# Two-layer trunk with four attention branches, gated merge and final normalisation

A Trainium2 kernel in Tile, and a series of changes to it. Each change is traced through the code, then its result is given.

The kernel runs two layers over 512 tokens of width 1024, kept transposed as a high and a low part in `hT` so that `mm3` can form near-fp32 products from three matmul passes. Each layer projects with weights streamed through `stage` into `w5` or `y4` tiles, computes four attention branches into `y[0]` to `y[3]`, merges them with tanh gates in `merge_chunks`, and multiplies by `w_out` before the residual and the norm. Attention units are scored in `ps_s` tiles, normalised in `su` tiles (the d branch works in `x4` and `su` tiles), transposed through `ps_t` into `pt` tiles, and summed into one `ps_o` bank per head pair. All tiles come from tagged pools with a fixed number of slots, and the framework derives semaphores from reads and writes. Tiles of one tag are first written in code order, while `tc.high_priority` lets later branches overtake other ready work.

## The inputs

The reference program's inputs, by name, type and shape:

~~~text
x: float32 [1, 512, 1024]
norm_g: float32 [2, 1024]
w_in: float32 [2, 1024, 3564]
mla_q_norm: float32 [2, 192]
mla_w_uq: float32 [2, 192, 384]
mla_kv_norm: float32 [2, 128]
mla_w_ukv: float32 [2, 128, 512]
nsa_pos: float32 [2, 2, 32, 64]
nsa_w1: float32 [2, 2, 2048, 128]
nsa_b1: float32 [2, 2, 128]
nsa_w2: float32 [2, 2, 128, 64]
nsa_b2: float32 [2, 2, 64]
w_branch: float32 [2, 4, 256, 1024]
w_merge: float32 [2, 4, 1024, 1024]
b_merge: float32 [2, 4, 1024]
w_out: float32 [2, 1024, 1024]
final_norm_g: float32 [1024]
~~~

## The kernel

This version passes the check below.

~~~python
import math
from contextlib import ExitStack
import numpy as np
import concourse.bass as bass
import concourse.tile as tile
from concourse import mybir
from concourse._compat import with_exitstack
F32 = mybir.dt.float32
F32R = mybir.dt.float32r
AF = mybir.ActivationFunctionType
OP = mybir.AluOpType
PSUM = bass.MemoryType.PSUM
P = 128
DEPTH, S, D, DIN = 2, 512, 1024, 3564
NT = S // P
KD = D // P
NH, HD = 4, 64
QR, KVR, ROPE = 192, 128, 32
HB = HD + ROPE
NCMP = 31
EPS = 1e-6
BIG = 1e30
SLOPES = [2.0 ** -(i + 1) for i in range(8)]
SLOPES_A, SLOPES_C = SLOPES[0::2], SLOPES[1::2]
COL = {}
_o = 0
for _n, _w in (("a_q", 256), ("a_k", 256), ("a_v", 256), ("a_gate", 256), ("b_cq", QR), ("b_ckv", KVR),
               ("b_kpe", ROPE), ("b_gate", 256), ("c_q", 256), ("c_kc", 64), ("c_vc", 64), ("c_ks", 64),
               ("c_vs", 64), ("c_kw", 64), ("c_vw", 64), ("c_g", 12), ("c_gate", 256), ("d_q", 256),
               ("d_k", 256), ("d_v", 256), ("d_gate", 256)):
    COL[_n] = _o
    _o += _w
assert _o == DIN
NB_W = QR + KVR + ROPE + 64 + 64 + 12
KPE0, VS0 = QR + KVR, QR + KVR + ROPE
WARM = 20
W_SHARE = 5
PV_GROUPS = ((0, 1), (2,), (3,))
N_S4, N_W5, N_TH, N_PT, N_SU, N_S2 = 11, 4, 2, 4, 5, 4
MERGE_REST = ((2, 0), (2, 1), (2, 3), (3, 0), (3, 3), (0, 3), (3, 1), (1, 3), (0, 2), (1, 2), (2, 2), (3, 2))
def shape_constants():
    f = np.float32
    p = np.arange(P)[:, None]
    j = np.arange(S)[None, :]
    d = p + (S - P) - j
    c = (d <= 128).astype(np.float64) + (d % 4 == 0) + (d % 16 == 0)
    ok = (d >= 0) & (c > 0)
    logc = np.log(np.where(ok, c, 1.0))
    tab_a = np.zeros((P, NH, S), f)
    for h in range(NH):
        tab_a[:, h] = np.where(ok, SLOPES_A[h] * d - logc, BIG)
    d1 = p + (S - P) - np.arange(S + 1)[None, :]
    mask_tab = np.where(d1 >= 0, 0.0, BIG).astype(f)
    dist_tab = np.where(d >= 0, d, BIG).astype(f)
    t = np.arange(S).reshape(NT, P).T
    n = np.arange(32)
    dc = t[:, :, None] - (16 * n + 31)
    cmp_tab = np.where((dc >= 0) & (n < NCMP), dc, BIG).astype(f)
    half = ROPE // 2
    inv = f(10000.0) ** (-np.arange(half, dtype=f) / f(half))
    ang = t.astype(f)[:, :, None] * inv.astype(f)
    rope_tab = np.stack([np.cos(ang), np.sin(ang)], 1).astype(f)
    small = np.zeros((P, 128 + 32 + 2), f)
    small[:, :128] = np.eye(P)
    small[:, 128:160] = p % 32 == n[None, :]
    for ch in range(2):
        for h in range(2):
            small[64 * h:64 * h + 64, 160 + ch] = -0.125 / SLOPES_C[2 * ch + h]
    return {"tab_a": tab_a, "mask_tab": mask_tab, "dist_tab": dist_tab, "cmp_tab": cmp_tab, "rope_tab": rope_tab, "small": small}
@with_exitstack
def hybrid_trunk(ctx: ExitStack, tc: tile.TileContext, x, norm_g, w_in, mla_q_norm, mla_w_uq, mla_kv_norm,
                 mla_w_ukv, nsa_pos, nsa_w1, nsa_b1, nsa_w2, nsa_b2, w_branch, w_merge, b_merge, w_out,
                 final_norm_g, tab_a_d, mask_tab_d, dist_tab_d, cmp_tab_d, rope_tab_d, small_d, out):
    nc = tc.nc
    V, A, G, T = nc.vector, nc.scalar, nc.gpsimd, nc.tensor
    const = ctx.enter_context(tc.tile_pool(name="const", bufs=1))
    wp = ctx.enter_context(tc.tile_pool(name="wp", bufs=1))
    sb = ctx.enter_context(tc.tile_pool(name="sb", bufs=1))
    ps = ctx.enter_context(tc.tile_pool(name="ps", bufs=1, space=PSUM))
    dram = ctx.enter_context(tc.tile_pool(name="dram", bufs=1, space=bass.MemoryType.DRAM))
    def pool_copy(o, i):
        G.tensor_scalar(o, i, 1.0, 1.0, op0=OP.mult, op1=OP.mult)
    n_names = [0]
    def mk(pool, shape, dt, tag, bufs):
        n_names[0] += 1
        return pool.tile(list(shape), dt, tag=tag, name=f"{tag}_{n_names[0]}", bufs=bufs)
    def s4(shape, dt=F32):
        return mk(sb, shape, dt, "s4", N_S4)
    def y4(shape, dt=F32):
        return mk(sb, shape, dt, "y4", 8)
    def x4(shape, dt=F32):
        return mk(sb, shape, dt, "x4", 4)
    def s2(shape, dt=F32):
        return mk(sb, shape, dt, "s2", N_S2)
    def th_tile():
        return mk(sb, [P, S], F32, "th", N_TH)
    def unit_tile():
        return mk(sb, [P, S], F32, "su", N_SU)
    def pt_tile():
        return mk(sb, [P, NT, P], F32, "pt", N_PT)
    def w5(shape, dt=F32):
        return mk(wp, shape, dt, "w5", N_W5)
    def stage(shape):
        return mk(wp, shape, F32, "stage", 3)
    def tiny(shape, tag="tiny", bufs=16):
        return mk(sb, shape, F32, tag, bufs)
    def ps_d():
        return mk(ps, [P, 512], F32, "pd", 3)
    def ps_s():
        return mk(ps, [P, 512], F32, "pss", 2)
    def ps_t():
        return mk(ps, [P, 512], F32, "pt", 2)
    def ps_o():
        return mk(ps, [P, 512], F32, "po", 1)
    small = const.tile([P, 162], F32, name="small")
    ident = small[:, :128]
    sel = small[:, 128:160]
    cscale = small[:, 160:162]
    mask_tab = const.tile([P, S + 1], F32, name="mask_tab")
    dist_tab = const.tile([P, S], F32, name="dist_tab")
    cmp_tab = const.tile([P, NT, 32], F32, name="cmp_tab")
    rope_tab = const.tile([P, 2, NT, ROPE // 2], F32, name="rope_tab")
    def load_tables():
        nc.sync.dma_start(rope_tab, rope_tab_d)
        nc.sync.dma_start(mask_tab, mask_tab_d)
        nc.sync.dma_start(dist_tab, dist_tab_d)
        nc.sync.dma_start(cmp_tab, cmp_tab_d)
    x_rows = x.rearrange("b s d -> (b s) d")
    out_rows = out.rearrange("b s d -> (b s) d")
    x_mid = dram.tile([S, D], F32, name="x_mid")
    hT = [const.tile([P, KD, S], F32R, name=f"hT{i}") for i in range(2)]
    def split(hi, lo, src, scale=None):
        if scale is None:
            A.activation(hi, src, AF.Copy)
            V.tensor_tensor(lo, src, hi.bitcast(F32), op=OP.subtract)
        else:
            A.activation(hi, src, AF.Copy, scale=scale)
            V.scalar_tensor_tensor(lo, src, scale, hi.bitcast(F32), op0=OP.mult, op1=OP.subtract)
    def shared_split(hi, lo, src, a):
        split(hi[:, :a], lo[:, :a], src[:, :a])
        pool_copy(hi[:, a:], src[:, a:])
        G.tensor_tensor(lo[:, a:], src[:, a:], hi[:, a:].bitcast(F32), op=OP.subtract)
    def mm3(acc, sh, sl, mh, ml, start, stop):
        T.matmul(acc, sh, mh, start=start, stop=False)
        T.matmul(acc, sh, ml, start=False, stop=False)
        T.matmul(acc, sl, mh, start=False, stop=stop)
    def bcast_rows(ap, n):
        return bass.AP(tensor=ap.tensor, offset=ap.offset, ap=[[0, P], [1, n]])
    half_neg = const.tile([P, 1], F32, name="half_neg")
    G.memset(half_neg, -0.5)
    def inv_sqrt(v, width=1):
        r = tiny([P, width])
        G.tensor_tensor(r, v, half_neg.to_broadcast([P, width]), op=OP.pow)
        return r
    def norm_rstd(parts):
        sq = tiny([P, 4])
        for i, x_ in enumerate(parts):
            A.activation(unit_tile()[:, :x_.shape[1]], x_, AF.Square, scale=D ** -0.5, accum_out=sq[:, i:i + 1])
        for i in range(1, len(parts)):
            G.tensor_scalar(sq[:, i:i + 1], sq[:, i:i + 1], sq[:, i - 1:i], EPS if i == 1 else 0.0,
                            op0=OP.add, op1=OP.add)
        return inv_sqrt(sq[:, len(parts) - 1:len(parts)])
    def norm_tile(xt, g_b, xn):
        r = norm_rstd(xt)
        for i in range(2):
            n_ = xn[:, 512 * i:512 * i + 512]
            V.scalar_tensor_tensor(n_, xt[i], r, g_b[i], op0=OP.mult, op1=OP.mult)
    def to_hT(xn, t):
        for b in range(2):
            pt = (ps_t, ps_s)[b]().rearrange("p (a q) -> p a q", a=4)
            for j in range(4):
                c = 4 * b + j
                T.transpose(pt[:, j, :], xn[:, c * P:(c + 1) * P], ident)
            split(hT[0][:, 4 * b:4 * b + 4, t * P:(t + 1) * P], hT[1][:, 4 * b:4 * b + 4, t * P:(t + 1) * P], pt)
    def wview(w, r0, rows, c0, cols):
        return w[r0:r0 + rows, c0:c0 + cols].rearrange("(k p) c -> p k c", p=P)
    def split_chunk(parts, nk):
        st = stage([P, nk, P])
        for k0, k1, c0, c1, ap in parts:
            nc.sync.dma_start(st[:, k0:k1, c0:c1], ap)
        hi, lo = w5([P, nk, P], F32R), w5([P, nk, P], F32R)
        shared_split(hi, lo, st, W_SHARE)
        return hi, lo
    def in_chunk(l, c0):
        return split_chunk([(0, KD, 0, P, wview(w_in[l], 0, D, c0, P))], KD)
    def proj_T(w, acc):
        hi, lo = w
        for k in range(KD):
            mm3(acc, hi[:, k], lo[:, k], hT[0][:, k], hT[1][:, k], k == 0, k == KD - 1)
    def natural_load(parts, width, q):
        st = stage([P, 2, width])
        for c0, c1, w, wc in parts:
            nc.sync.dma_start(st[:, :, c0:c1], wview(w, q * 256, 256, wc, c1 - c0))
        return st
    def natural_split(st, width, alloc, first=False):
        hi, lo = (alloc([P, 2, width], F32R) for _ in range(2))
        if first:
            shared_split(hi, lo, st, 1)
        else:
            split(hi, lo, st)
        return hi, lo
    def natural_weights(parts, width, mixed=False):
        return [natural_split(natural_load(parts, width, q), width, w5 if mixed and q % 2 else y4)
                for q in range(4)]
    def nb_parts(l):
        return [(0, 352, w_in[l], COL["b_cq"]), (352, 416, w_in[l], COL["c_vs"]), (416, NB_W, w_in[l], COL["c_vw"])]
    def proj_nat(ws, src, t, acc, cols=slice(None)):
        for k in range(KD):
            hi, lo = ws[k // 2]
            tok = slice(t * P, (t + 1) * P)
            mm3(acc, src[0](k)[:, tok], src[1](k)[:, tok], hi[:, k % 2, cols], lo[:, k % 2, cols], k == 0,
                k == KD - 1)
    h_src = (lambda k: hT[0][:, k], lambda k: hT[1][:, k])
    def qk_unit(passes, qt, width):
        s = ps_s()
        for i, (q, k) in enumerate(passes):
            T.matmul(s[:, :width], q[:, qt * P:(qt + 1) * P], k[:, :width], start=i == 0, stop=i == len(passes) - 1)
        return s
    def stacked(q, k, h):
        return (q[:, h], k[0]), (q[:, h], k[1])
    def softmax_unit(s, table, scale, width, gate=None):
        e = unit_tile()
        st = tiny([P, 3], "stat", 12)
        V.tensor_tensor_reduce(e[:, :width], s[:, :width], table, op0=OP.add, op1=OP.min, scale=scale,
                               scalar=3e38, accum_out=st[:, 0:1])
        A.activation(e[:, :width], e[:, :width], AF.Exp, scale=-1.0, bias=st[:, 0:1], accum_out=st[:, 1:2])
        V.reciprocal(st[:, 2:3], st[:, 1:2])
        if gate is None:
            G.tensor_scalar(e[:, :width], e[:, :width], st[:, 2:3], 1.0, op0=OP.mult, op1=OP.mult)
        else:
            G.tensor_scalar(e[:, :width], e[:, :width], st[:, 2:3], gate, op0=OP.mult, op1=OP.mult)
        return e
    def after(first, then, why):
        tc.add_manual_dep(then.ins, first.ins.name, mybir.DependencyInfo(
            mybir.DependencyClass.Sync, mybir.DependencyReason.DATA), reason=why)
    def pv_cluster(units, acc):
        blocks = [(u, kb) for u in units for kb in range(u[1] + 1)]
        n = len(blocks)
        pTs = []
        for h in range(2):
            pt = ps_t().rearrange("p (a q) -> p a q", a=4)
            for i, (u, kb) in enumerate(blocks):
                T.transpose(pt[:, i], u[0][h][:, kb * P:(kb + 1) * P], ident)
            pT = pt_tile()
            ready = A.activation(pT[:, :n], pt[:, :n], AF.Copy)
            pTs.append(pT)
        for i, ((_, qt, v, started, last), kb) in enumerate(blocks):
            for h in range(2):
                pv = T.matmul(acc[64 * h:64 * h + 64, qt * P:(qt + 1) * P], v(h, kb), pTs[h][:, i],
                              start=(kb == 0 and not started), stop=(kb == qt and last), skip_group_check=True)
                if kb == 0:
                    after(ready, pv, "both heads together")
    def finish_pair(acc, g, y, c):
        t = unit_tile()
        done = V.scalar_tensor_tensor(t, acc, 0.5, g[:, c], op0=OP.mult, op1=OP.mult)
        A.activation(y[0][:, c], t, AF.Copy)
        V.tensor_tensor(y[1][:, c], t, y[0][:, c].bitcast(F32), op=OP.subtract)
        return done
    def rope_nat(dst1, dst2, x1, x2, shape, cos, sin):
        a, b = tiny(shape, "rope", 2), tiny(shape, "rope", 2)
        G.tensor_tensor(a, x1, sin, op=OP.mult)
        G.tensor_tensor(b, x2, sin, op=OP.mult)
        G.tensor_tensor(dst1, x1, cos, op=OP.mult)
        G.tensor_tensor(dst2, x2, cos, op=OP.mult)
        G.tensor_tensor(dst1, dst1, b, op=OP.subtract)
        G.tensor_tensor(dst2, dst2, a, op=OP.add)
    posT, bmT = [], []
    def vectors_on_partitions():
        for l in range(DEPTH):
            pos_st, bm_st = s2([32, P]), s2([32, P])
            nc.sync.dma_start(pos_st, nsa_pos[l].rearrange("s (q r) d -> (s q) (r d)", r=2))
            nc.sync.dma_start(bm_st, b_merge[l].rearrange("i (c p) -> (i c) p", p=P))
            posT.append(tiny([P, 32], "posT", 2))
            bmT.append(tiny([P, 32], "bmT", 2))
            pt = ps_t()
            T.transpose(pt[:, :32], pos_st, ident[:32, :32])
            T.transpose(pt[:, 32:64], bm_st, ident[:32, :32])
            V.tensor_copy(posT[l], pt[:, :32])
            A.activation(bmT[l], pt[:, 32:64], AF.Copy, scale=0.5)
    def merge_chunks(l, plan, ys, am, mT):
        for cp, i in plan:
            first = cp not in am
            if first:
                am[cp] = [s4([P, 2, S]), 0]
            acc, am[cp][1] = am[cp][0], am[cp][1] + 1
            last = am[cp][1] == 4
            if last:
                mT[cp] = [(x4 if cp < 2 else s4)([P, 2, S], F32R) for _ in range(2)]
            for j in range(2):
                c = 2 * cp + j
                w = split_chunk([(0, KD, 0, P, wview(w_merge[l, i], 0, D, P * c, P)),
                                 (KD, KD + 2, 0, P, wview(w_branch[l, i], 0, 256, P * c, P))], KD + 2)
                pg = ps_d()
                proj_T(w, pg)
                th = th_tile()
                A.activation(th, pg, AF.Tanh, scale=0.5, bias=bmT[l][:, 8 * i + c:8 * i + c + 1])
                pb = ps_d()
                for k in range(2):
                    mm3(pb, w[0][:, KD + k], w[1][:, KD + k], ys[i][0][:, k], ys[i][1][:, k], k == 0, k == 1)
                if first:
                    V.scalar_tensor_tensor(acc[:, j], th, 1.0, pb, op0=OP.add, op1=OP.mult)
                else:
                    V.scalar_tensor_tensor(th, th, 1.0, pb, op0=OP.add, op1=OP.mult)
                    G.tensor_tensor(acc[:, j], acc[:, j], th, op=OP.add)
                if last:
                    split(mT[cp][0][:, j], mT[cp][1][:, j], acc[:, j], scale=0.5)
    def load_gain(ap):
        g_b = s4([P, 2, 512])
        nc.sync.dma_start(g_b.rearrange("p a c -> p (a c)"), bcast_rows(ap, D))
        return g_b[:, 0], g_b[:, 1]
    x_in, nb_w0 = [], []
    for t in range(NT):
        x_in.append(x4([P, D]))
        for c0 in range(0, D, 512 if t == 0 else D):
            c = slice(c0, c0 + (512 if t == 0 else D))
            nc.sync.dma_start(x_in[t][:, c], x_rows[t * P:(t + 1) * P, c])
        if t == 0:
            nc.sync.dma_start(small, small_d)
            g_b = load_gain(norm_g[0])
        nb_w0.append(natural_split(natural_load(nb_parts(0), NB_W, t), NB_W, y4, first=True))
    warm = mk(sb, [P, S], F32R, "su", N_SU)
    V.memset(warm.bitcast(F32), 0.0)
    for i in range(WARM):
        T.matmul(ps_d(), warm[:, :P], warm, start=True, stop=True)
    for t in range(NT):
        norm_tile((x_in[t][:, :512], x_in[t][:, 512:]), g_b, x_in[t])
        to_hT(x_in[t], t)
    vectors_on_partitions()
    for l in range(DEPTH):
        nb_w = nb_w0 if l == 0 else natural_weights(nb_parts(l), NB_W)
        gain = const.tile([P, QR + KVR], F32, name=f"gain{l}", tag="gain")
        nc.sync.dma_start(gain[:, :QR], bcast_rows(mla_q_norm[l], QR))
        nc.sync.dma_start(gain[:, QR:], bcast_rows(mla_kv_norm[l], KVR))
        nb = []
        cv = sb.tile([P, NT, 140], F32, tag="cv", name=f"cv{l}", bufs=1)
        kpe = sb.tile([P, NT, ROPE], F32, tag="kpe", name=f"kpe{l}", bufs=1)
        for t in range(NT):
            acc = ps_o() if t == 3 else ps_d()
            proj_nat(nb_w, h_src, t, acc[:, :NB_W])
            n_ = s2([P, KPE0])
            A.activation(n_, acc[:, :KPE0], AF.Copy)
            V.tensor_copy(kpe[:, t], acc[:, KPE0:KPE0 + ROPE])
            V.tensor_copy(cv[:, t], acc[:, VS0:NB_W])
            nb.append(n_)
        if l == 0:
            load_tables()
        for t in range(NT):
            sq = tiny([P, 2])
            j_ = unit_tile()
            A.activation(j_[:, :QR], nb[t][:, :QR], AF.Square, scale=(KVR / QR) ** 0.5, accum_out=sq[:, 0:1])
            A.activation(j_[:, QR:KPE0], nb[t][:, QR:], AF.Square, accum_out=sq[:, 1:2])
            G.tensor_scalar(sq, sq, 1.0 / KVR, EPS, op0=OP.mult, op1=OP.add)
            r = inv_sqrt(sq, 2)
            V.scalar_tensor_tensor(nb[t][:, :QR], nb[t][:, :QR], r[:, 0:1], gain[:, :QR], op0=OP.mult, op1=OP.mult)
            V.scalar_tensor_tensor(nb[t][:, QR:], nb[t][:, QR:], r[:, 1:2], gain[:, QR:], op0=OP.mult, op1=OP.mult)
        cq = [x4([HB, 2, S], F32R) for _ in range(2)]
        ckv = x4([P, 2, S], F32R)
        for th in range(2):
            pt = ps_t().rearrange("p (k a q) -> p k a q", k=2, a=2)
            for a in range(2):
                for k in range(2):
                    T.transpose(pt[:HB, k, a], nb[2 * th + a][:, k * HB:(k + 1) * HB], ident)
            tk = slice(2 * th * P, (2 * th + 2) * P)
            split(cq[0][:, :, tk], cq[1][:, :, tk], pt[:HB].rearrange("p k a q -> p k (a q)"))
        pt = ps_t()
        for t in range(NT):
            T.transpose(pt[:, t * P:(t + 1) * P], nb[t][:, QR:], ident)
        split(ckv[:, 0], ckv[:, 1], pt)
        na_w = natural_weights([(0, 256, w_in[l], COL["a_v"]), (256, 512, w_in[l], COL["d_v"])], 512)
        v_ad = [s4([P, NT, 256]) for _ in range(2)]
        for t in range(NT):
            acc = ps_d()
            proj_nat(na_w, h_src, t, acc)
            A.activation(v_ad[0][:, t], acc[:, :256], AF.Copy)
            V.tensor_copy(v_ad[1][:, t], acc[:, 256:])
        st = stage([P, 2, 512])
        nc.sync.dma_start(st[:HB, :, :NH * HB], mla_w_uq[l].rearrange("(k p) c -> p k c", p=HB))
        uq = [w5([HB, 2, NH * HB], F32R) for _ in range(2)]
        split(uq[0], uq[1], st[:HB, :, :NH * HB])
        st = stage([P, 512])
        nc.sync.dma_start(st, mla_w_ukv[l])
        ukv = w5([P, 2, 512], F32R)
        split(ukv[:, 0], ukv[:, 1], st)
        cos = rope_tab[:, 0, :, None, :].to_broadcast([P, NT, 2, ROPE // 2])
        sin = rope_tab[:, 1, :, None, :].to_broadcast([P, NT, 2, ROPE // 2])
        kpe_r = sb.tile([P, NT, ROPE], F32, tag="kpe_r", name=f"kpe_r{l}", bufs=1)
        rope_nat(kpe_r[:, :, :16], kpe_r[:, :, 16:], kpe[:, :, :16], kpe[:, :, 16:], [P, NT, 16],
                 rope_tab[:, 0], rope_tab[:, 1])
        qn = [s4([P, NT, 2, HB]) for _ in range(2)]
        kn = [s4([P, NT, 2, HB]) for _ in range(2)]
        v_b = s4([P, NT, 256])
        for t in range(NT):
            tok = slice(t * P, (t + 1) * P)
            acc = ps_d()
            for k in range(2):
                mm3(acc[:, :NH * HB], cq[0][:, k, tok], cq[1][:, k, tok], uq[0][:, k], uq[1][:, k], k == 0, k == 1)
            a4 = acc[:, :NH * HB].rearrange("p (h c) -> p h c", h=NH)
            for pr in range(2):
                A.activation(qn[pr][:, t], a4[:, 2 * pr:2 * pr + 2], AF.Copy)
            acc = ps_d()
            mm3(acc, ckv[:, 0, tok], ckv[:, 1, tok], ukv[:, 0], ukv[:, 1], True, True)
            a4 = acc.rearrange("p (h c) -> p h c", h=NH)
            for pr in range(2):
                V.tensor_copy(kn[pr][:, t, :, :HD], a4[:, 2 * pr:2 * pr + 2, :HD])
            V.tensor_copy(v_b[:, t].rearrange("p (h c) -> p h c", h=NH), a4[:, :, HD:])
        for pr in range(2):
            pe = qn[pr][:, :, :, HD:]
            rope_nat(pe[:, :, :, :16], pe[:, :, :, 16:], pe[:, :, :, :16], pe[:, :, :, 16:], [P, NT, 2, 16], cos, sin)
            G.tensor_copy(kn[pr][:, :, :, HD:], kpe_r[:, :, None, :].to_broadcast([P, NT, 2, ROPE]))
        def q_chunk(name, c, scale, alloc=s4):
            acc = ps_d()
            proj_T(in_chunk(l, COL[name] + c * P), acc)
            o = alloc([P, 2, S], F32R)
            for h in range(2):
                r, rl = slice(64 * h, 64 * h + 64), slice(64 - 64 * h, 128 - 64 * h)
                sc = scale if isinstance(scale, float) else scale[r]
                A.activation(o[r, h], acc[r], AF.Copy, scale=sc)
                V.scalar_tensor_tensor(o[rl, h], acc[r], sc, o[r, h].bitcast(F32), op0=OP.mult, op1=OP.subtract)
            return o
        def k_chunk(name, c, alloc=s4):
            acc = ps_d()
            proj_T(in_chunk(l, COL[name] + c * P), acc)
            out_ = []
            for h in range(2):
                o = alloc([P, 2, S], F32R)
                r, rd = slice(64 * h, 64 * h + 64), slice(64 - 64 * h, 128 - 64 * h)
                A.activation(o[r, 0], acc[r], AF.Copy)
                V.tensor_tensor(o[r, 1], acc[r], o[r, 0].bitcast(F32), op=OP.subtract)
                pool_copy(o[rd], o[r])
                out_.append((o[:, 0], o[:, 1]))
            return out_
        def gate_chunks(name):
            g = s4([P, 2, S])
            for c in range(2):
                acc = ps_d()
                proj_T(in_chunk(l, COL[name] + c * P), acc)
                th = th_tile()
                A.activation(th, acc, AF.Tanh, scale=0.5)
                V.scalar_tensor_tensor(g[:, c], th, 1.0, acc, op0=OP.add, op1=OP.mult)
            return g
        def new_y():
            return y4([P, 2, S], F32R), y4([P, 2, S], F32R)
        def pair_softmax(passes, vf, acc, tabf):
            for qts in PV_GROUPS:
                units = []
                for qt in qts:
                    w = (qt + 1) * P
                    units.append(([softmax_unit(qk_unit(passes(h), qt, w), tabf(h)[:, S - w:], 1.0, w)
                                   for h in range(2)], qt, vf, False, True))
                pv_cluster(units, acc)
        def compress():
            b1 = tiny([P, 2], "b1", 1)
            nc.sync.dma_start(b1, nsa_b1[l].rearrange("s p -> p s"))
            b2k = tiny([P, 1], "b2k", 1)
            for hf in range(2):
                nc.sync.dma_start(b2k[64 * hf:64 * hf + 64], nsa_b2[l, 0].rearrange("(d o) -> d o", o=1))
            b2v = tiny([P, 64], "b2v", 1)
            nc.sync.dma_start(b2v, bcast_rows(nsa_b2[l, 1], 64))
            w2k = tiny([P, 2, 64], "w2k", 1)
            w2v = tiny([P, 64], "w2v", 1)
            for hf in range(2):
                nc.sync.dma_start(w2k[:, hf], nsa_w2[l, 0])
            nc.sync.dma_start(w2v, nsa_w2[l, 1])
            acc = ps_d()
            proj_T(in_chunk(l, COL["c_kc"]), acc)
            blocks = []
            for s_ in range(2):
                sm = s2([P, 16, 32])
                V.memset(sm[:, :, NCMP:], 0.0)
                tokv = acc[64 * s_:64 * s_ + 64].rearrange("p (n q r) -> p r q n", r=2, q=8)
                for r in range(2):
                    for qh in range(2):
                        src = tokv[:, r, :, qh:qh + NCMP]
                        pos = posT[l][64 * r:64 * r + 64, 16 * s_ + 8 * qh:16 * s_ + 8 * qh + 8, None]
                        V.tensor_tensor(sm[64 * r:64 * r + 64, 8 * qh:8 * qh + 8, :NCMP], src,
                                        pos.to_broadcast([64, 8, NCMP]), op=OP.add)
                blocks.append(sm)
            acc = ps_d()
            proj_T(split_chunk([(0, KD, 0, 64, wview(w_in[l], 0, D, COL["c_ks"], 64)),
                                (0, KD, 64, 128, wview(w_in[l], 0, D, COL["c_kw"], 64))], KD), acc)
            ks, kw = s4([P, 2, S], F32R), s4([P, 2, S], F32R)
            for j, o in ((0, ks), (1, kw)):
                src = acc[64 * j:64 * j + 64]
                split(o[:64, 0], o[:64, 1], src)
                for z in range(2):
                    pool_copy(o[64:, z], o[:64, z])
            hid = tiny([P, 2, 32], "hid", 1)
            acc = ps_d()
            for s_ in range(2):
                for hf in range(2):
                    w1 = stage([P, 8, P])
                    nc.sync.dma_start(w1, nsa_w1[l, s_, 1024 * hf:1024 * hf + 1024].rearrange("(q p) c -> p q c", p=P))
                    for q in range(8 * hf, 8 * hf + 8):
                        g = 32 * (q % 4)
                        T.matmul(acc[g:g + 32, s_ * P:(s_ + 1) * P], blocks[s_][:, q], w1[:, q % 8], start=q < 4,
                                 stop=q >= 12, skip_group_check=True)
            gs = s2([P, 2, P])
            A.activation(gs, acc[:, :2 * P].rearrange("p (s c) -> p s c", s=2), AF.Copy)
            pt = ps_t()
            for s_ in range(2):
                T.matmul(pt[:, 32 * s_:32 * s_ + 32], gs[:, s_], sel, start=True, stop=True)
                V.tensor_scalar(hid[:, s_], pt[:, 32 * s_:32 * s_ + 32], b1[:, s_:s_ + 1], None, op0=OP.add)
            c0 = math.sqrt(2.0 / math.pi)
            u = tiny([P, 64], "gelu", 1)
            hf_ = hid.rearrange("p s n -> p (s n)")
            V.tensor_tensor(u, hf_, hf_, op=OP.mult)
            V.tensor_scalar(u, u, 0.044715, 1.0, op0=OP.mult, op1=OP.add)
            V.tensor_tensor(u, u, hf_, op=OP.mult)
            A.activation(u, u, AF.Tanh, scale=c0)
            V.tensor_scalar(u, u, 0.5, 0.5, op0=OP.mult, op1=OP.add)
            V.tensor_tensor(hf_, u, hf_, op=OP.mult)
            pt = ps_t()
            T.matmul(pt[:, :32], w2k.rearrange("p a d -> p (a d)"), hid[:, 0], start=True, stop=True)
            kc = tiny([P, 32], "kc", 1)
            V.tensor_scalar(kc, pt[:, :32], b2k, None, op0=OP.add)
            hv4 = tiny([P, NH, 32], "hv4", 1)
            V.tensor_copy(hv4, hid[:, 1][:, None, :].to_broadcast([P, NH, 32]))
            pt = ps_t()
            T.matmul(pt[:, :64], hv4.rearrange("p h n -> p (h n)"), w2v, start=True, stop=True)
            vbd = tiny([P, 2, P], "vbd", 1)
            V.memset(vbd, 0.0)
            for h in range(NH):
                V.tensor_tensor(vbd[32 * h:32 * h + 32, h // 2, 64 * (h % 2):64 * (h % 2) + 64],
                                pt[32 * h:32 * h + 32, :64], b2v[32 * h:32 * h + 32], op=OP.add)
            return ks, kw, kc, vbd
        y = {}
        mark = tc.cur_priority
        a_q, a_k, d_q, d_k = [], [], [], []
        am, mT = {}, {}
        gb = gate_chunks("b_gate")
        for c in range(2):
            d_q.append(q_chunk("d_q", c, 0.125))
            d_k.append(k_chunk("d_k", c))
        ga = gate_chunks("a_gate")
        with tc.high_priority(offset=tc.cur_priority - mark):
            y[1] = new_y()
            for pr in range(2):
                qT, kT = [], []
                for src, dst, sc in ((qn[pr], qT, -float(HB) ** -0.5), (kn[pr], kT, None)):
                    for h in range(2):
                        pt = ps_t()
                        for t in range(NT):
                            T.transpose(pt[:HB, t * P:(t + 1) * P], src[:, t, h], ident)
                        o = x4([HB, 2, S], F32R)
                        split(o[:, 0], o[:, 1], pt[:HB], scale=sc)
                        dst.append((o[:, 0], o[:, 1]))
                acc = ps_o()
                pair_softmax(lambda h: ((qT[h][0], kT[h][0]), (qT[h][0], kT[h][1]), (qT[h][1], kT[h][0])),
                             lambda h, kb: v_b[:, kb, (2 * pr + h) * 64:(2 * pr + h + 1) * 64], acc,
                             lambda h: mask_tab[:, :S])
                finish_pair(acc, gb, y[1], pr)
        tab_a = []
        for pr in range(2):
            t_ = x4([P, 2, S])
            nc.sync.dma_start(t_, tab_a_d[:, 2 * pr:2 * pr + 2])
            tab_a.append(t_)
        mark = tc.cur_priority
        for c in range(2):
            a_q.append(q_chunk("a_q", c, -0.125, y4))
            a_k.append(k_chunk("a_k", c, y4))
        with tc.high_priority(offset=tc.cur_priority - mark):
            y[0] = new_y()
            for pr in range(2):
                acc = ps_o()
                pair_softmax(lambda h: stacked(a_q[pr], a_k[pr][h], h),
                             lambda h, kb: v_ad[0][:, kb, (2 * pr + h) * 64:(2 * pr + h + 1) * 64], acc,
                             lambda h: tab_a[pr][:, h])
                finish_pair(acc, ga, y[0], pr)
        mark = tc.cur_priority
        merge_chunks(l, ((0, 1),), y, am, mT)
        gd = gate_chunks("d_gate")
        ks, kw, kc, vbd = compress()
        merge_chunks(l, ((1, 0),), y, am, mT)
        c_q = [q_chunk("c_q", c, cscale[:, c:c + 1]) for c in range(2)]
        cg = tiny([P, NT, 12], "cg", 1)
        A.activation(cg, cv[:, :, 128:], AF.Tanh, scale=0.5)
        V.tensor_scalar(cg, cg, 0.5, 0.5, op0=OP.mult, op1=OP.add)
        cgv = cg.rearrange("p t (h j) -> p t h j", j=3)
        mark_c = tc.cur_priority
        merge_chunks(l, ((1, 1),), y, am, mT)
        gc = gate_chunks("c_gate")
        merge_chunks(l, ((0, 0),), y, am, mT)
        with tc.high_priority(offset=tc.cur_priority - mark):
            y[3] = new_y()
            for pr in range(2):
                ze = [(x4([P, 2, 512]), x4([P, 2, 512]), unit_tile().rearrange("p (h c) -> p h c", h=2)) for _ in range(2)]
                place = ((1, 384, 512), (2, 0, 256), (1, 0, 384), (0, 0, 512))
                def part(i, qt, h):
                    j, c0, c1 = place[qt]
                    return ze[i][j][:, h, c0:c1]
                for qt in (3, 2, 0, 1):
                    w = (qt + 1) * P
                    for h in range(2):
                        s = qk_unit(stacked(d_q[pr], d_k[pr][h], h), qt, w)
                        V.tensor_tensor(part(0, qt, h), s[:, :w], mask_tab[:, S + 1 - w:], op=OP.subtract)
                for j in range(3):
                    V.tensor_scalar(ze[1][j], ze[0][j], 30.0, None, op0=OP.min)
                    ex = A.activation(ze[1][j], ze[1][j], AF.Exp)
                with tc.issue_after(ex.ins):
                    for j in range(3):
                        A.activation(ze[1][j], ze[1][j], AF.Ln, bias=1.0)
                for j in range(3):
                    V.tensor_tensor(ze[1][j], ze[0][j], ze[1][j], op=OP.max)
                    for qt in range(NT):
                        if place[qt][0] == j:
                            for h in range(2):
                                er = part(1, qt, h)[:, ::-1]
                                V.tensor_tensor_scan(er, er, er, 0.0, op0=OP.add, op1=OP.bypass)
                    V.tensor_tensor(ze[0][j], ze[0][j], ze[1][j], op=OP.subtract)
                    A.activation(ze[0][j], ze[0][j], AF.Exp)
                acc = ps_o()
                for qts in ((3,), (2,), (0, 1)):
                    pv_cluster([([part(0, qt, h) for h in range(2)], qt,
                                 lambda h, kb: v_ad[1][:, kb, (2 * pr + h) * 64:(2 * pr + h + 1) * 64], False, True)
                                for qt in qts], acc)
                d_done = finish_pair(acc, gd, y[3], pr)
        with tc.high_priority(offset=tc.cur_priority - mark_c):
            sT = ps_s()
            for h in range(NH):
                T.matmul(sT[32 * h:32 * h + 32], kc, c_q[h // 2][:, h % 2].bitcast(F32), start=True, stop=True,
                         skip_group_check=True)
            sT_ = unit_tile()
            A.activation(sT_, sT, AF.Copy)
            pt = ps_t()
            for t in range(NT):
                T.transpose(pt[:, t * P:(t + 1) * P], sT_[:, t * P:(t + 1) * P], ident)
            ec = unit_tile()
            ecv = ec.rearrange("p (t h n) -> p t h n", t=NT, h=NH)
            V.tensor_tensor(ecv, pt.rearrange("p (t h n) -> p t h n", t=NT, h=NH),
                            cmp_tab[:, :, None, :].to_broadcast([P, NT, NH, 32]), op=OP.add)
            m16 = tiny([P, NH * NT], "m16", 3)
            e16 = ec.rearrange("p (u n) -> p u n", n=32)
            V.tensor_reduce(m16, e16, axis=mybir.AxisListType.X, op=OP.min)
            V.tensor_scalar(m16, m16, 1e29, None, op0=OP.min)
            V.tensor_tensor(e16, e16, m16[:, :, None].to_broadcast([P, NH * NT, 32]), op=OP.subtract)
            for h in range(NH):
                A.activation(ecv[:, :, h], ecv[:, :, h], AF.Exp, scale=-SLOPES_C[h])
            s16 = tiny([P, NH * NT], "m16", 3)
            V.tensor_reduce(s16, e16, axis=mybir.AxisListType.X, op=OP.add)
            V.tensor_scalar(s16, s16, 1e-30, None, op0=OP.max)
            r16 = tiny([P, NH * NT], "m16", 3)
            V.reciprocal(r16, s16)
            V.tensor_tensor(r16.rearrange("p (t h) -> p t h", h=NH), r16.rearrange("p (t h) -> p t h", h=NH),
                            cgv[:, :, :, 0], op=OP.mult)
            V.tensor_tensor(e16, e16, r16[:, :, None].to_broadcast([P, NH * NT, 32]), op=OP.mult)
            pc = ecv
            pt = ps_t()
            for t in range(NT):
                T.transpose(pt[:, t * P:(t + 1) * P], pc[:, t].rearrange("p h n -> p (h n)"), ident)
            pcT = unit_tile()
            A.activation(pcT, pt, AF.Copy)
            y[2] = new_y()
            for pr in range(2):
                acc = ps_o()
                first = T.matmul(acc, vbd[:, pr], pcT, start=True, stop=False, skip_group_check=True)
                if pr == 0:
                    tc.add_manual_dep(first.ins, d_done.ins.name, mybir.DependencyInfo(
                        mybir.DependencyClass.Sync, mybir.DependencyReason.DATA), reason="bank order")
                for qt in range(NT):
                    w = (qt + 1) * P
                    units = []
                    for part, kt in ((1, ks), (2, kw)):
                        es = []
                        for h in range(2):
                            hh = 2 * pr + h
                            s = qk_unit(stacked(c_q[pr], (kt[:, 0], kt[:, 1]), h), qt, w)
                            es.append(softmax_unit(s, dist_tab[:, S - w:], SLOPES_C[hh], w,
                                                   gate=cgv[:, qt, hh, part:part + 1]))
                        units.append((es, qt, lambda h, kb, v0=64 * part - 64: cv[:, kb, v0:v0 + 64], True, part == 2))
                    for us in ([units] if qt < 2 else [units[:1], units[1:]]):
                        pv_cluster(us, acc)
                finish_pair(acc, gc, y[2], pr)
        merge_chunks(l, MERGE_REST, y, am, mT)
        last = l == DEPTH - 1
        xs = []
        for t in range(NT):
            src = (x_rows if l == 0 else x_mid)[t * P:(t + 1) * P]
            xh = [unit_tile(), s2([P, S])]
            for hf in range(2):
                nc.sync.dma_start(xh[hf], src[:, 512 * hf:512 * hf + 512])
            xs.append(xh)
        g_b = load_gain(final_norm_g if last else norm_g[l + 1])
        m_src = (lambda k: mT[k // 2][0][:, k % 2], lambda k: mT[k // 2][1][:, k % 2])
        for hf in range(2):
            ws = natural_weights([(0, 512, w_out[l], 512 * hf)], 512, True)
            for t in range(NT):
                rows = slice(t * P, (t + 1) * P)
                cuts = (0, 256, 512) if last and hf == 1 and t == NT - 1 else (0, 512)
                parts = [xs[t][0]]
                for c0, c1 in zip(cuts, cuts[1:]):
                    acc = ps_d()
                    proj_nat(ws, m_src, t, acc[:, :c1 - c0], slice(c0, c1))
                    xh = xs[t][hf][:, c0:c1]
                    V.tensor_tensor(xh, acc[:, :c1 - c0], xh, op=OP.add)
                    parts.append(xh)
                if hf == 0:
                    continue
                if last:
                    r = norm_rstd(parts)
                    A.activation(xs[t][0], xg[t], AF.Copy, scale=r)
                    V.scalar_tensor_tensor(xs[t][1], xs[t][1], r, g_b[1], op0=OP.mult, op1=OP.mult)
                    for i in range(2):
                        (nc.sync, nc.scalar)[i].dma_start(out_rows[rows, 512 * i:512 * i + 512], xs[t][i])
                else:
                    for i in range(2):
                        nc.sync.dma_start(x_mid[rows, 512 * i:512 * i + 512], xs[t][i])
                    xn = s4([P, D])
                    norm_tile(xs[t], g_b, xn)
                    to_hT(xn, t)
            if last and hf == 0:
                xg = []
                for t in range(NT):
                    xg.append(th_tile() if t < 2 else pt_tile().rearrange("p a q -> p (a q)"))
                    G.tensor_tensor(xg[t], xs[t][0], g_b[0], op=OP.mult)
_INS = ["x", "norm_g", "w_in", "mla_q_norm", "mla_w_uq", "mla_kv_norm", "mla_w_ukv", "nsa_pos", "nsa_w1",
        "nsa_b1", "nsa_w2", "nsa_b2", "w_branch", "w_merge", "b_merge", "w_out", "final_norm_g"]
_OUTS = [((1, 512, 1024), "float32")]
def kernel(**inputs):
    import concourse.bacc as _bacc
    from concourse.bass_utils import run_bass_kernel_spmd as _run
    nc = _bacc.Bacc("TRN2", target_bir_lowering=False, num_devices=1)
    arrays, args = {}, []
    named = [(n, np.ascontiguousarray(inputs[n])) for n in _INS] + list(shape_constants().items())
    for name, a in named:
        arrays[f"in_{name}_dram"] = a
        args.append(nc.dram_tensor(f"in_{name}_dram", a.shape, mybir.dt.from_np(a.dtype), kind="ExternalInput").ap())
    for i, (shape, dtype) in enumerate(_OUTS):
        dt = mybir.dt.from_np(np.dtype(dtype))
        args.append(nc.dram_tensor(f"out_{i}_dram", shape, dt, kind="ExternalOutput").ap())
    with tile.TileContext(nc, schedule_with_timeline_sim=True) as tc:
        hybrid_trunk(tc, *args)
    r = _run(nc, [arrays], core_ids=[0])
    return r.results[0]["out_0_dram"]
~~~

## The check

Each version is built for the chip and then run in the instruction-level simulator with its race detector on. The run must end, and the outputs must be finite and agree with the reference within bounds. A version can fail by a data race (a PSUM bank conflict among them), a semaphore race, a deadlock, NaN or inf, wrong values, a read of memory that it has not written, or a refusal by the build. The simulator fills memory that was never written with NaN and refuses most reads of bytes that still belong to an earlier tile. Tile gives a tile its slot at its first write; tiles of one tag take their slots in the order in which the code first writes them, while other ready work may be reordered; a deadlock over slots is found when the kernel is built.

## Change 1, to the kernel above

~~~diff
--- before.py
+++ after.py
@@ -33,7 +33,7 @@
 assert _o == DIN
 NB_W = QR + KVR + ROPE + 64 + 64 + 12
 KPE0, VS0 = QR + KVR, QR + KVR + ROPE
-WARM = 20
+WARM = 12
 W_SHARE = 5
 PV_GROUPS = ((0, 1), (2,), (3,))
 N_S4, N_W5, N_TH, N_PT, N_SU, N_S2 = 11, 4, 2, 4, 5, 4
@@ -308,23 +308,37 @@
         g_b = s4([P, 2, 512])
         nc.sync.dma_start(g_b.rearrange("p a c -> p (a c)"), bcast_rows(ap, D))
         return g_b[:, 0], g_b[:, 1]
-    x_in, nb_w0 = [], []
+    x_in, nb_w0, nb_st = [], [], []
+    g_row = tiny([1, D], "g_row", 1)
+    ones = tiny([1, P], "ones", 1)
+    V.memset(ones, 1.0)
+    warm = mk(sb, [P, S], F32R, "su", N_SU)
+    V.memset(warm.bitcast(F32), 0.0)
     for t in range(NT):
         x_in.append(x4([P, D]))
         for c0 in range(0, D, 512 if t == 0 else D):
             c = slice(c0, c0 + (512 if t == 0 else D))
             nc.sync.dma_start(x_in[t][:, c], x_rows[t * P:(t + 1) * P, c])
         if t == 0:
-            nc.sync.dma_start(small, small_d)
-            g_b = load_gain(norm_g[0])
-        nb_w0.append(natural_split(natural_load(nb_parts(0), NB_W, t), NB_W, y4, first=True))
-    warm = mk(sb, [P, S], F32R, "su", N_SU)
-    V.memset(warm.bitcast(F32), 0.0)
-    for i in range(WARM):
-        T.matmul(ps_d(), warm[:, :P], warm, start=True, stop=True)
+            nc.scalar.dma_start(g_row, norm_g[0:1])
+            nc.scalar.dma_start(small, small_d)
+        if t < 3:
+            nb_st.append(natural_load(nb_parts(0), NB_W, t))
+    g_0 = s4([P, 2, 512])
+    for i in range(2):
+        acc = ps_d()
+        T.matmul(acc, ones, g_row[:, 512 * i:512 * i + 512], start=True, stop=True)
+        A.activation(g_0[:, i], acc, AF.Copy)
+    g_b = g_0[:, 0], g_0[:, 1]
     for t in range(NT):
         norm_tile((x_in[t][:, :512], x_in[t][:, 512:]), g_b, x_in[t])
         to_hT(x_in[t], t)
+        if t == 0:
+            for i in range(WARM):
+                T.matmul(ps_d(), warm[:, :P], warm, start=True, stop=True)
+            for q in range(3):
+                nb_w0.append(natural_split(nb_st[q], NB_W, y4, first=True))
+            nb_w0.append(natural_split(natural_load(nb_parts(0), NB_W, 3), NB_W, y4, first=True))
     vectors_on_partitions()
     for l in range(DEPTH):
         nb_w = nb_w0 if l == 0 else natural_weights(nb_parts(l), NB_W)
~~~

The change reworks the start: `norm_g[0]` arrives as one row in `g_row` and is spread over the partitions by a matmul with `ones`, and the warm-up matmuls and first weight splits move behind the first tile's normalisation. Two things are to be checked: whether the new `g_row` and `ones` tags fit in SBUF beside the existing pools, and whether each `stage` slot is released before the fourth `natural_load` needs it.

Per partition, pool `sb` holds eleven `s4`, eight `y4` and four `x4` tiles of 4,096 bytes, and four `s2`, two `th`, five `su` and four `pt` tiles of 2,048: 94,208 + 30,720 = 124,928 bytes. `cv`, `kpe`, `kpe_r` and the small tags, padded to 32 bytes, add 9,344, giving 134,272. `g_row` and `ones` are new tags, and a one-partition tile reserves its row on all 128 partitions, so they add 4,096 and 512: 138,880 bytes.

`const` takes about 39,900 bytes, 32,768 of them for the two `hT` tiles, and `wp` takes 7 × 5,120 = 35,840. The Trainium skill's page on SBUF gives about 208 KiB usable, 212,992 bytes, so about 137,250 remain. The earlier total fitted; 138,880 does not.

The three `stage` slots go to the loads under `if t < 3`. Their three `natural_split` calls, which need only six of eight `y4` slots, stand before the fourth `natural_load`, so that place holds. The build refuses `sb` for size before anything is scheduled.

Verdict: the build refuses it.

Result: the version was refused by the build.

~~~text
ValueError: Not enough space for pool "sb" with 135.625 kb per partition, max_allocated=0 in MemoryType.SB. There was 133.875 kb per partition left
  Pool allocated at kernel.py:78
  line 745, in kernel: hybrid_trunk(tc, *args)
~~~

## Change 2, to the kernel above

~~~diff
--- before.py
+++ after.py
@@ -246,10 +246,8 @@
             pTs.append(pT)
         for i, ((_, qt, v, started, last), kb) in enumerate(blocks):
             for h in range(2):
-                pv = T.matmul(acc[64 * h:64 * h + 64, qt * P:(qt + 1) * P], v(h, kb), pTs[h][:, i],
-                              start=(kb == 0 and not started), stop=(kb == qt and last), skip_group_check=True)
-                if kb == 0:
-                    after(ready, pv, "both heads together")
+                T.matmul(acc[64 * h:64 * h + 64, qt * P:(qt + 1) * P], v(h, kb), pTs[h][:, i],
+                         start=(kb == 0 and not started), stop=(kb == qt and last), skip_group_check=True)
     def finish_pair(acc, g, y, c):
         t = unit_tile()
         done = V.scalar_tensor_tensor(t, acc, 0.5, g[:, c], op0=OP.mult, op1=OP.mult)
~~~

The change removes from `pv_cluster` the manual dependency that made each head's first value matmul of a unit wait for `ready`, the second head's copy out of PSUM. Two things are to be checked: whether every matmul that reads `pTs[h]` is still ordered after the copy that fills it, and whether the matmuls into `acc` keep an order in which no `start` clears a group still accumulating in the same partitions.

`A.activation(pT[:, :n], pt[:, :n], AF.Copy)` fills one `pt` tile per head, and head `h` reads it as `pTs[h][:, i]` with `i` below `n`. A read of a tile is ordered behind the write of the same bytes without any manual edge, so each head's matmuls wait for that head's copy. The removed edge only made head 0 wait for head 1's copy as well, whose data head 0 never reads.

Every cluster matmul writes `acc`, one `ps_o` bank, and accesses to one bank of a tile keep code order. The Trainium skill's page on PSUM says that a group's first matmul clears written bits over the whole bank in the quadrants it writes, leaving data alone. Head 0 owns partitions 0–63 and head 1 64–127, so neither clears the other. `blocks` lists all `kb` of a unit before the next unit: for `(0, 1)` the single block of `qt` 0 is finished when `qt` 1 starts. With `started` true the only `start` is the earlier `vbd` matmul. No open group is cleared.

Verdict: it passes the check.

Result: the version passed the check.

## Change 3, to the kernel above

This one passes the check and is taken as given; a later change starts from it.

~~~diff
--- before.py
+++ after.py
@@ -174,12 +174,13 @@
             split(hT[0][:, 4 * b:4 * b + 4, t * P:(t + 1) * P], hT[1][:, 4 * b:4 * b + 4, t * P:(t + 1) * P], pt)
     def wview(w, r0, rows, c0, cols):
         return w[r0:r0 + rows, c0:c0 + cols].rearrange("(k p) c -> p k c", p=P)
+    w_split = []
     def split_chunk(parts, nk):
         st = stage([P, nk, P])
         for k0, k1, c0, c1, ap in parts:
             nc.sync.dma_start(st[:, k0:k1, c0:c1], ap)
         hi, lo = w5([P, nk, P], F32R), w5([P, nk, P], F32R)
-        shared_split(hi, lo, st, W_SHARE)
+        w_split.append(shared_split(hi, lo, st, W_SHARE))
         return hi, lo
     def in_chunk(l, c0):
         return split_chunk([(0, KD, 0, P, wview(w_in[l], 0, D, c0, P))], KD)
~~~

## Change 4, on top of change 3

~~~diff
--- before.py
+++ after.py
@@ -33,7 +33,7 @@
 assert _o == DIN
 NB_W = QR + KVR + ROPE + 64 + 64 + 12
 KPE0, VS0 = QR + KVR, QR + KVR + ROPE
-WARM = 20
+WARM = 12
 W_SHARE = 5
 PV_GROUPS = ((0, 1), (2,), (3,))
 N_S4, N_W5, N_TH, N_PT, N_SU, N_S2 = 11, 4, 2, 4, 5, 4
@@ -132,14 +132,13 @@
     def split(hi, lo, src, scale=None):
         if scale is None:
             A.activation(hi, src, AF.Copy)
-            V.tensor_tensor(lo, src, hi.bitcast(F32), op=OP.subtract)
-        else:
-            A.activation(hi, src, AF.Copy, scale=scale)
-            V.scalar_tensor_tensor(lo, src, scale, hi.bitcast(F32), op0=OP.mult, op1=OP.subtract)
+            return V.tensor_tensor(lo, src, hi.bitcast(F32), op=OP.subtract)
+        A.activation(hi, src, AF.Copy, scale=scale)
+        return V.scalar_tensor_tensor(lo, src, scale, hi.bitcast(F32), op0=OP.mult, op1=OP.subtract)
     def shared_split(hi, lo, src, a):
-        split(hi[:, :a], lo[:, :a], src[:, :a])
+        A.activation(hi[:, :a], src[:, :a], AF.Copy)
         pool_copy(hi[:, a:], src[:, a:])
-        G.tensor_tensor(lo[:, a:], src[:, a:], hi[:, a:].bitcast(F32), op=OP.subtract)
+        return V.tensor_tensor(lo, src, hi.bitcast(F32), op=OP.subtract)
     def mm3(acc, sh, sl, mh, ml, start, stop):
         T.matmul(acc, sh, mh, start=start, stop=False)
         T.matmul(acc, sh, ml, start=False, stop=False)
@@ -227,9 +226,9 @@
         A.activation(e[:, :width], e[:, :width], AF.Exp, scale=-1.0, bias=st[:, 0:1], accum_out=st[:, 1:2])
         V.reciprocal(st[:, 2:3], st[:, 1:2])
         if gate is None:
-            G.tensor_scalar(e[:, :width], e[:, :width], st[:, 2:3], 1.0, op0=OP.mult, op1=OP.mult)
+            V.tensor_scalar(e[:, :width], e[:, :width], st[:, 2:3], None, op0=OP.mult)
         else:
-            G.tensor_scalar(e[:, :width], e[:, :width], st[:, 2:3], gate, op0=OP.mult, op1=OP.mult)
+            V.tensor_scalar(e[:, :width], e[:, :width], st[:, 2:3], gate, op0=OP.mult, op1=OP.mult)
         return e
     def after(first, then, why):
         tc.add_manual_dep(then.ins, first.ins.name, mybir.DependencyInfo(
@@ -309,23 +308,40 @@
         g_b = s4([P, 2, 512])
         nc.sync.dma_start(g_b.rearrange("p a c -> p (a c)"), bcast_rows(ap, D))
         return g_b[:, 0], g_b[:, 1]
-    x_in, nb_w0 = [], []
+    x_in, nb_w0, nb_st = [], [], []
+    g_row = s4([P, D])[:1]
+    ones = unit_tile()[:1, :P]
+    V.memset(ones, 1.0)
+    warm = mk(sb, [P, S], F32R, "su", N_SU)
+    V.memset(warm.bitcast(F32), 0.0)
     for t in range(NT):
         x_in.append(x4([P, D]))
         for c0 in range(0, D, 512 if t == 0 else D):
             c = slice(c0, c0 + (512 if t == 0 else D))
             nc.sync.dma_start(x_in[t][:, c], x_rows[t * P:(t + 1) * P, c])
         if t == 0:
-            nc.sync.dma_start(small, small_d)
-            g_b = load_gain(norm_g[0])
-        nb_w0.append(natural_split(natural_load(nb_parts(0), NB_W, t), NB_W, y4, first=True))
-    warm = mk(sb, [P, S], F32R, "su", N_SU)
-    V.memset(warm.bitcast(F32), 0.0)
-    for i in range(WARM):
-        T.matmul(ps_d(), warm[:, :P], warm, start=True, stop=True)
+            nc.scalar.dma_start(g_row, norm_g[0:1])
+            nc.scalar.dma_start(small, small_d)
+        if t < 3:
+            nb_st.append(natural_load(nb_parts(0), NB_W, t))
+    g_0 = s4([P, 2, 512])
+    for i in range(2):
+        acc = ps_d()
+        T.matmul(acc, ones, g_row[:, 512 * i:512 * i + 512], start=True, stop=True)
+        if i == 0:
+            A.activation(g_0[:, i], acc, AF.Copy)
+        else:
+            V.tensor_copy(g_0[:, i], acc)
+    g_b = g_0[:, 0], g_0[:, 1]
     for t in range(NT):
         norm_tile((x_in[t][:, :512], x_in[t][:, 512:]), g_b, x_in[t])
         to_hT(x_in[t], t)
+        if t == 0:
+            for i in range(WARM):
+                T.matmul(ps_d(), warm[:, :P], warm, start=True, stop=True)
+            for q in range(3):
+                nb_w0.append(natural_split(nb_st[q], NB_W, y4, first=True))
+            nb_w0.append(natural_split(natural_load(nb_parts(0), NB_W, 3), NB_W, y4, first=True))
     vectors_on_partitions()
     for l in range(DEPTH):
         nb_w = nb_w0 if l == 0 else natural_weights(nb_parts(l), NB_W)
@@ -489,7 +505,7 @@
             acc = ps_d()
             for s_ in range(2):
                 for hf in range(2):
-                    w1 = stage([P, 8, P])
+                    w1 = s4([P, 8, P])
                     nc.sync.dma_start(w1, nsa_w1[l, s_, 1024 * hf:1024 * hf + 1024].rearrange("(q p) c -> p q c", p=P))
                     for q in range(8 * hf, 8 * hf + 8):
                         g = 32 * (q % 4)
@@ -571,6 +587,7 @@
         merge_chunks(l, ((0, 1),), y, am, mT)
         gd = gate_chunks("d_gate")
         ks, kw, kc, vbd = compress()
+        n_10 = len(w_split)
         merge_chunks(l, ((1, 0),), y, am, mT)
         c_q = [q_chunk("c_q", c, cscale[:, c:c + 1]) for c in range(2)]
         cg = tiny([P, NT, 12], "cg", 1)
@@ -578,6 +595,7 @@
         V.tensor_scalar(cg, cg, 0.5, 0.5, op0=OP.mult, op1=OP.add)
         cgv = cg.rearrange("p t (h j) -> p t h j", j=3)
         mark_c = tc.cur_priority
+        n_11 = len(w_split)
         merge_chunks(l, ((1, 1),), y, am, mT)
         gc = gate_chunks("c_gate")
         merge_chunks(l, ((0, 0),), y, am, mT)
@@ -601,7 +619,9 @@
                     for j in range(3):
                         A.activation(ze[1][j], ze[1][j], AF.Ln, bias=1.0)
                 for j in range(3):
-                    V.tensor_tensor(ze[1][j], ze[0][j], ze[1][j], op=OP.max)
+                    larger = V.tensor_tensor(ze[1][j], ze[0][j], ze[1][j], op=OP.max)
+                    if j < 2:
+                        after(w_split[(n_10 + 2, n_11 + 3)[pr] + j], larger, "weights first")
                     for qt in range(NT):
                         if place[qt][0] == j:
                             for h in range(2):
~~~

The change reworks the start, moves split and softmax work from `G` to `V`, puts `w1` in `s4` tiles, and makes `larger` wait for chosen `w_split` entries. Two things are to be checked: whether each chosen split can finish without a slot or result that only work after `larger` provides, and whether the `s4` slots suffice for the `w1` tiles in code order.

`shared_split` now returns its `V.tensor_tensor`, so each `w_split` entry is an instruction. `g_row` and `ones` take `s4` and `su` slots, so `sb` keeps its size, and the fourth `natural_load` stands after the three splits that free its `stage` slot. After `n_10`, merge `(1, 0)` appends two entries and `c_q` two, so pair 0 awaits the `c_q` splits. After `n_11`, merge `(1, 1)` and `c_gate` append two each, so pair 1 awaits the second `c_gate` chunk and the first of merge `(0, 0)`. Each split needs a `stage` slot, freed by an earlier chunk's split, and two of four `w5` slots, freed by earlier chunks' matmuls. Those read `hT`, `y[0]` and `y[1]`, and their results drain, some through `th`, into `s4` tiles or, for `a_q` and `a_k`, `y4` tiles and, for `c_kc`, `s2` tiles.

When `w1` comes, `v_ad[1]`, two `d_q`, four `d_k`, `am[0]`, `gd`, `ks` and `kw` fill 11 of 11 `s4` slots. Pair 0's `qk_unit` calls stand before `larger`, write `ps_s`, and are the last readers of one `d_q` and two `d_k` tiles. Three `w1` tiles take those slots, and the fourth follows the first's eight matmuls. `am[1]` and two `c_q` tiles come next. `gc` takes a slot from pair 1's `qk_unit` calls, which wait on pair 0's freed `x4` tiles and not on `gc`. Every wait ends on work ahead of its `larger`.

Verdict: it passes the check.

Result: the version passed the check.

## Change 5, on top of change 4

~~~diff
--- before.py
+++ after.py
@@ -545,9 +545,9 @@
         a_q, a_k, d_q, d_k = [], [], [], []
         am, mT = {}, {}
         gb = gate_chunks("b_gate")
-        for c in range(2):
-            d_q.append(q_chunk("d_q", c, 0.125))
-            d_k.append(k_chunk("d_k", c))
+        d_q.append(q_chunk("d_q", 0, 0.125))
+        d_k.append(k_chunk("d_k", 0))
+        ks, kw, kc, vbd = compress()
         ga = gate_chunks("a_gate")
         with tc.high_priority(offset=tc.cur_priority - mark):
             y[1] = new_y()
@@ -586,7 +586,8 @@
         mark = tc.cur_priority
         merge_chunks(l, ((0, 1),), y, am, mT)
         gd = gate_chunks("d_gate")
-        ks, kw, kc, vbd = compress()
+        d_q.append(q_chunk("d_q", 1, 0.125))
+        d_k.append(k_chunk("d_k", 1))
         n_10 = len(w_split)
         merge_chunks(l, ((1, 0),), y, am, mT)
         c_q = [q_chunk("c_q", c, cscale[:, c:c + 1]) for c in range(2)]
~~~

The change moves `compress()` ahead of `a_gate` and the second `d_q` and `d_k` chunks to just after `d_gate`. Two things are to be checked: whether the `s4` tiles, first written in the new order, each get a slot whose release waits on no later `s4` tile, and whether the `w_split` entries that `larger` awaits can complete before the `d` branch frees its tiles.

The `s4` tiles first written before `compress()` and still to be read by a branch are two `v_ad`, two `qn`, two `kn`, `v_b`, `gb`, one `d_q` and two `d_k`: 11 of 11. Next in code order come `ks`, `kw` and four `w1` tiles. So the `split(o[:64, 0], o[:64, 1], src)` that first writes `ks` needs a release. `qn` and `kn` are read by the b branch's transposes into `ps_t` tiles. `v_b` and `gb` are read later in that branch, and the a and d branches' `ps_s` tiles come after the b branch's.

`ps_t` tiles are also first written in code order, whatever the priority, and `compress()` now puts three ahead of the b branch. The first is the product of `gs` and `sel`; `gs` copies `acc`, and `acc` is computed from `w1`. So `ks` waits for `qn`, whose transposes wait for that `ps_t` tile, which waits for `w1`, which waits behind `ks`.

`n_10` is read after the moved chunks, so `n_10 + 2` still selects the `c_q` splits; `larger` adds nothing to this circle. The build finds a deadlock.

Verdict: it deadlocks.

Result: the version deadlocked.

~~~text
DeadlockException: Deadlock detected!
Tile vbd_1063_5581 (needed by I-5582, InstMemset from kernel.py::538) is waiting for a slot of tag 'vbd' of pool 'sb' (bufs=1); all of that tag's slots are held by vbd_189_1021.
Tile b1_1033_5418 (needed by I-5419, InstDMACopy from kernel.py::470) is waiting for a slot of tag 'b1' of pool 'sb' (bufs=1); all of that tag's slots are held by b1_159_858.
Tile b2k_1034_5420 (needed by I-5421, InstDMACopy from kernel.py::473) is waiting for a slot of tag 'b2k' of pool 'sb' (bufs=1); all of that tag's slots are held by b2k_160_860.
Tile b2v_1035_5423 (needed by I-5424, InstDMACopy from kernel.py::475) is waiting for a slot of tag 'b2v' of pool 'sb' (bufs=1); all of that tag's slots are held by b2v_161_863.
[cut]
~~~
